# A change to a kernel

A Trainium2 kernel in raw Bass. Each change is traced through the code before it is run; then its result is given, and at the end why.

## The inputs

From the reference program:

~~~python
D_MODEL = 1024
BATCH = 1
SEQ = 512
DEPTH = 1
CHUNK = 64
RET_HEADS = 4
RET_QK_DIM = 256
RET_V_DIM = 256
RET_QK = RET_HEADS * RET_QK_DIM
RET_V = RET_HEADS * RET_V_DIM
POOL_WINDOWS = (2, 4, 8, 16)
POOL_GROUPS = 4
POOL_GROUP_DIM = 256
POOL_WIDTH = POOL_GROUPS * POOL_GROUP_DIM
N_BRANCH = 2
IN_WIDTH = 2 * RET_QK + 2 * RET_V + POOL_WIDTH + N_BRANCH * D_MODEL
D_FF = 2816
ROPE_BASE = 10000.0
NORM_EPS = 1e-6
FFN_RES_WEIGHT = 0.5
D_MIX = D_MODEL
D_CONV = D_MIX // 2
CONV_GROUPS = 8
CONV_GROUP_DIM = D_CONV // CONV_GROUPS
CONV_WIDTH = 3
GDN_HEADS = 4
GDN_HEAD_DIM = (D_MIX - D_CONV) // GDN_HEADS
GDN_WIDTH = GDN_HEADS * GDN_HEAD_DIM
GDN_CONV_WIDTH = 4
GDN_CHUNK = 64
D_IN_PROJ = 3 * D_CONV + 4 * GDN_WIDTH + 2 * GDN_HEADS
_drawn_inputs = setup_inputs
def setup_inputs(seed=0):
    out = dict(first_inputs(seed))
    for name, value in second_inputs(seed + 1).items():
        if name != "x":
            out[name + "_2"] = value
    return out
def setup_inputs(seed=0):
    import zlib
    import numpy as np
    out = dict(_drawn_inputs(seed))
    spreads = {}
    factors = {'norm_ffn1': 3.792,
     'norm_mix': 2.679,
     'gate_bias': 8.0,
     'pool_scale': 4.948,
     'norm_ffn2': 5.662,
     'gdn_dt_bias_2': 64.0,
     'gdn_out_norm_2': 3.844,
     'ffn2_norm_2': 3.477,
     'gdn_A_log_2': 8.0}
    for name, (base, spread) in spreads.items():
        noise = np.random.default_rng([zlib.crc32(name.encode()), seed]).standard_normal(out[name].shape)
        drawn = base * np.exp(spread * noise) if base else spread * noise
        out[name] = __import__('jax').numpy.asarray(drawn.astype(out[name].dtype))
    for name, factor in factors.items():
        out[name] = (out[name] * factor).astype(out[name].dtype)
    return out
~~~

## The kernel

This version passes the check below. Parts that the changes do not touch are left out, as marked.

~~~python
from contextlib import ExitStack
import numpy as np
import concourse.bass as bass
from concourse import mybir
F32 = mybir.dt.float32
F32R = mybir.dt.float32r
ALU = mybir.AluOpType
ACT = mybir.ActivationFunctionType
P = 128
S = 512
D = 1024
KD = D // P
# ... lines 13 to 15 left out
NT = S // P
# ... lines 17 to 21 left out
HI_SLOTS = 4
# ... lines 23 to 25 left out
TILES = 8
# ... lines 27 to 59 left out
OUT_SEQ, OUT_END = [], []
# ... lines 61 to 85 left out
    after, _free[slot] = _free[slot], NB
# ... lines 87 to 126 left out
ONCE = ("rows", "kk", "qk", "turnl", "turna", "ks", "qs", "vn", "su", "av", "turno", "kn", "ka", "lb", "qsum", "turnk", "turnv",
        "csum", "chi", "clo", "sqq", "kc", "ve", "exp", "lt", "at", "ya", "yb", "vnc", "oq", "osq", "ort", "oh", "csq", "crt",
# ... lines 129 to 162 left out
BANKED = ("ab", "turnab", "cum", "turnk", "turnv", "rows", "kk", "qk", "turnl", "turna", "turnx", "first", "second",
# ... lines 164 to 168 left out
RING = {job: int(bank) for job, bank in zip([job for job in PE_ORDER if job[0] in BANKED and job not in
                                             [("ab", (part,)) for part in range(1, 4)]], BANKS)}
VEC = {}
NV = 0
# ... lines 173 to 184 left out
LANES = NT // 2
# ... lines 186 to 198 left out
def build(nc, weights, x_t, vectors, const0, const1, const2, out):
    with ExitStack() as ctx:
# ... lines 201 to 211 left out
        at = 0
        h, at = sbuf_at("h", at, [KD, S])
        x_hi, at = sbuf_at("x_hi", at, [KD, S], F32R)
        x_lo, at = sbuf_at("x_lo", at, [KD, S], F32R)
        wide = 4 * TILES * P
        w_at = [at + i * wide for i in range(4)]
        at += 4 * wide
        w_hi, at = sbuf_at("w_hi", at, [HI_SLOTS, TILES * P], F32R)
        square_r, _ = sbuf_at("square_r", at, [2, S], F32R)
        square, at = sbuf_at("square", at, [2, S])
        sumsq, at = sbuf_at("sumsq", at, [S])
        root, at = sbuf_at("root", at, [8])
        inv, at = sbuf_at("inv", at, [8])
        rstd, at = sbuf_at("rstd", at, [S])
        vec, at = sbuf_at("vec", at, [NV])
        cst, at = sbuf_at("cst", at, [NC0])
        rtok, at = sbuf_at("rtok", at, [8])
        w_ab, at = sbuf_at("w_ab", at, [KD, 16], F32R)
        ones_r, at = sbuf_at("ones_r", at, [P], F32R)
        gain3, at = sbuf_at("gain3", at, [KD])
        arena = (at + 2047) // 2048 * 2048
# ... lines 233 to 255 left out
        qk, a = sbuf_at("qk", half, [4, S])
# ... lines 257 to 261 left out
        v_tok, a = sbuf_at("v_tok", a, [NT, D])
        mix_hi, a = sbuf_at("mix_hi", a, [KD, S], F32R)
        mix_lo, a = sbuf_at("mix_lo", a, [KD, S], F32R)
        p_raw, b = sbuf_at("p_raw", a, [2, PADP + S])
        p_sum, b = sbuf_at("p_sum", b, [2, PADP + S])
        p_out, pool_end = sbuf_at("p_out", b, [2, S])
        scored, b = sbuf_at("scored", a, [S + 384 + 256 + 128])
        rot, b = sbuf_at("rot", b, [4, S])
        m_tmp, b = sbuf_at("m_tmp", max(pool_end, b), [2, S])
        m_sig, b = sbuf_at("m_sig", b, [2, S])
        assert b == MIX_END
        k1c, b = sbuf_at("k1c", b, [NC1])
        final_hi, _ = sbuf_at("final_hi", arena, [4, S], F32R)
        pair_lt, _ = sbuf_at("pair_lt", arena + 2 * 4 * S, [LANES, S])
        pair_y, _ = sbuf_at("pair_y", arena + 4 * 4 * S, [LANES, S])
        pair_v, _ = sbuf_at("pair_v", arena + 6 * 4 * S, [LANES, S])
        final_lo, a = sbuf_at("final_lo", arena + 4 * 4 * S, [4, S], F32R)
        k_t, a = sbuf_at("k_t", a, [HEADS, S])
        q_t, a = sbuf_at("q_t", a, [HEADS, S])
        pair_x, _ = sbuf_at("pair_x", a, [LANES, S])
        pair_p, _ = sbuf_at("pair_p", a + 2 * 4 * S, [LANES, S])
        z_t, a = sbuf_at("z_t", a, [HEADS, S])
        lower_x, a = sbuf_at("lower_x", a, [HEADS, S])
        gdn_hi, _ = sbuf_at("gdn_hi", a, [HEADS, S], F32R)
        y_inv_t, a = sbuf_at("y_inv_t", a, [HEADS, S])
        gdn_lo, _ = sbuf_at("gdn_lo", a, [HEADS, S], F32R)
        decay_a, a = sbuf_at("decay_a", a, [HEADS, S])
        level_mp, a = sbuf_at("level_mp", a, [HEADS, S])
        v_tk, a = sbuf_at("v_tk", a, [NT, HEADS, W2])
        k_tk, a = sbuf_at("k_tk", a, [NT - 1, HEADS, W2])
        c_raw, a = sbuf_at("c_raw", a, [2, 4 + S])
        c_acc, a = sbuf_at("c_acc", a, [2, S])
        c_gate_r, _ = sbuf_at("c_gate_r", a, [2, S], F32R)
        c_gate, a = sbuf_at("c_gate", a, [2, S])
        c_y, a = sbuf_at("c_y", a, [2, S])
        v_t = c_y
        group_r, _ = sbuf_at("group_r", a + 4 * C_GROUP, [P], F32R)
        k2c, a = sbuf_at("k2c", a, [NC2])
        small, a = sbuf_at("small", a, [24 * 16])
        rstd2, a = sbuf_at("rstd2", a, [S])
        eps_t, a = sbuf_at("eps_t", a, [S])
        assert a <= LIMIT
        state = sumsq[:, :].rearrange("p (h n) -> p h n", h=HEADS)
        def chunk(t, c):
            return t[:, :, c * P:(c + 1) * P]
        accs = ctx.enter_context(nc.psum_tensor("accs", [P, 4, S], F32))
        sums = ctx.enter_context(nc.psum_tensor("sums", [P, S], F32))
# ... lines 309 to 314 stand in the diff
        eps, one = cst[:, C_EPS:C_EPS + 1], cst[:, C_ONE:C_ONE + 1]
        def vcol(name, j, n=1):
            return vec[:, VEC[name] + j:VEC[name] + j + n]
        def gain_of(r, m):
            return gain3[:, m:m + 1] if r == 3 else vcol(GAIN[r], m)
        SMALL = ["g", "beta", "z", "nz", "u", "w", "lnw", "eq", "d", "cum", "total", "e_cum", "e_left", "e_total",
                 "neg_a", "ab4", "nk", "n2", "beta_n", "beta_n2", "read", "e_q", "msq"]
        def sm(name):
            i = 16 * SMALL.index(name)
            return small[:, i:i + 16]
        def per_head(name, c):
            i = 16 * SMALL.index(name) + 4 * c
            return small[:, i:i + 4].unsqueeze(2).to_broadcast([P, HEADS, P])
        def halves(t, odd, lane):
            return t[:, odd::2, 2 * lane * P:2 * (lane + 1) * P]
        def pair_of(t, lane):
            return t[:, lane, :].rearrange("p (h n) -> p h n", h=HEADS)
        def two(t, lane):
            return t[:, lane, :].rearrange("p (h n) -> p h n", h=2)
        def over_heads(column):
            return k2c[:, column:column + P].unsqueeze(1).to_broadcast([P, HEADS, P])
        ident_h = cst[:, C_IDENT:C_IDENT + P].unsqueeze(1).to_broadcast([P, HEADS, P])
        def bank_h(bank):
            return bank[:, :].rearrange("p (h n) -> p h n", h=HEADS)
        def scored_at(i):
            return i * S - P * (i * (i - 1) // 2)
        x_loaded = [sem(f"x_loaded{i}") for i in range(len(X_PARTS))]
        cleared = sem("cleared")
        w_summed = sem("w_summed")
        x_mixed = sem("x_mixed")
        b22_done = sem("b22_done")
        xm_hi_done = sem("xm_hi_done")
        xm_done = sem("xm_done")
        w_begun = sem("w_begun")
        w_split_begun = sem("w_split_begun")
        quad = sem("quad")
        f_acted = sem("f_acted")
        tile_done = sem("tile_done")
        h_added = sem("h_added")
        tables_loaded = sem("tables_loaded")
        cst_loaded = sem("cst_loaded")
        k1_loaded = sem("k1_loaded")
        k2_loaded = sem("k2_loaded")
        loaded = [sem(f"loaded{i}") for i in range(BUFFERS)]
        hi_split = sem("hi_split")
        lo_split = sem("lo_split")
        block_done = sem("block_done")
# ... lines 362 to 389 left out
        scores_done = sem("scores_done")
        weighted = sem("weighted")
        av_done = sem("av_done")
        ret_copied = sem("ret_copied")
# ... lines 394 to 496 left out
            SPLIT[name] = len(SPLIT)
        GAIN = ["norm_ffn1", "norm_mix", "norm_ffn2", "ffn1_norm_2", "mix_norm_2", "ffn2_norm_2", None]
        FFN_NORM = [0, 2, 3, 5]
        END = {"block": block_done, "tile": tile_done}
        def made(d, name):
            return 7 * SEVEN[d] + ["u2", "c11", "u3", "c22", "c21", "c12", "gate"].index(name) + 1
        def made_before(d, name):
            return made(max(e for e in SEVEN if e < d), name)
        def hid_of(d):
            first = 2 * (d % sum(HALVES) - (HALVES[0] if d % sum(HALVES) >= HALVES[0] else 0))
            return slice(first, first + 2)
        block = ctx.enter_context(nc.Block())
        @block.sync
        def _(sp):
            def load(i):
                slot, after = LOADS[i]
                if after >= 0:
                    sp.wait_ge(block_done, after + 1)
                sp.dma_start(w_raw[slot][:, :], weights[i]).then_inc(loaded[slot], 16)
            sp.dma_start(w_raw[RAW[0]][:, 0:BEGIN], weights[0][:, 0:BEGIN]).then_inc(w_begun, 16)
            sp.dma_start(vec[:, :], vectors).then_inc(tables_loaded, 16)
            sp.dma_start(w_raw[RAW[0]][:, BEGIN:], weights[0][:, BEGIN:]).then_inc(loaded[RAW[0]], 16)
            for i, (begin, end) in enumerate(X_PARTS):
                if i >= 2:
                    sp.dma_start(h[:, begin:end, :], x_t[:, begin:end, :]).then_inc(x_loaded[i], 16)
            for i in range(1, NLOADS):
                load(i)
                if i == 1:
                    sp.dma_start(cst[:, :], const0).then_inc(cst_loaded, 16)
            for t in range(2):
                half = slice(t * S // 2, (t + 1) * S // 2)
                for i, m in enumerate(LAST_ORDER):
                    if m in POOL_LAST:
                        sp.wait_ge(h_final, KD + len(POOL_LAST) * t + POOL_LAST.index(m) + 1)
                    else:
                        sp.wait_ge(y_ready, len(DVE_LAST) * t + DVE_LAST.index(m) + 1)
                    sp.dma_start(out[:, m, half], h[:, m, half]).then_inc(stored, 16)
            sp.wait_ge(stored, 2 * 16 * KD)
        @block.tensor
        def _(pe):
            def product(n, j, bank, hi, lo, start, stop, read_between=False):
                w = slice(j * P, (j + 1) * P)
                pe.matmul(bank, w_hi[:, n % HI_SLOTS, w], hi, start=start, stop=False, skip_group_check=read_between)
                pe.matmul(bank, w_hi[:, n % HI_SLOTS, w], lo, start=False, stop=False, skip_group_check=read_between)
                return pe.matmul(bank, w_lo[LO[n]][:, w], hi, start=False, stop=stop, skip_group_check=read_between)
            def take_block(n):
                pe.wait_ge(lo_split, n + 1)
# ... lines 544 to 550 stand in the diff
                    if tiles:
                        pe.wait_ge(tiles, k + 1)
# ... lines 553 to 560 stand in the diff
                if SUM[name]:
                    pe.wait_ge(rooted, SUM[name])
                if name == "ret0":
                    pe.wait_ge(tok_copied, 1)
                if name == "norm5":
                    pe.wait_ge(factors, FACTOR["e_q"])
                for i, source in enumerate(sources):
                    last = pe.matmul(sums[:, :], ones, source, start=i == 0, stop=i == len(sources) - 1)
                last.then_inc(summed, 1)
            def split_sum(name, pair=None):
                pair = square_r if pair is None else pair
                if SPLIT[name] == 0:
                    pe.wait_ge(rounded, 1)
                pe.wait_ge(sum_lo, SPLIT[name] + 1)
                if SUM[name]:
                    pe.wait_ge(rooted, SUM[name])
                if name == "ret0":
                    pe.wait_ge(tok_copied, 1)
                if name == "norm5":
                    pe.wait_ge(factors, FACTOR["e_q"])
                pe.matmul(sums[:, :], ones_r[:, :], pair[:, 1, :], start=True, stop=False)
                pe.matmul(sums[:, :], ones_r[:, :], pair[:, 0, :], start=False, stop=True).then_inc(summed, 1)
            def token_turn(name):
                pe.wait_ge(normed, WIDE[name] + 1)
                for t in range(NT):
                    last = pe.transpose(sums[:, t:t + 1], rstd[0:1, t * P:(t + 1) * P], ident[0:1, 0:1])
                last.then_inc(tok_turned, 1)
            def operands(i, k):
                even, odd = 2 * k, 2 * k + 1
                if i == P1:
                    return x_hi[:, even, t1], x_lo[:, even, t1]
                if i == P2:
                    return x_hi[:, odd, t1], x_lo[:, odd, t1]
                if i == P3:
                    return x_hi[:, odd, t2], x_lo[:, odd, t2]
                x = {P6: T2, P7: U3, P5: U1, P4: U4}[i]
                return xm_hi[:, k, x, :], xm_lo[:, k, x, :]
            def quadrants(f, d, n0, drain):
                for i in range(7):
                    n = n0 + i
                    take_block(n)
                    if i == P1:
                        pe.wait_ge(*((drained, drain - 2) if drain else (quad, made(d - 1, "c11"))))
                        bank = r_a
                    if i == P6:
                        pe.wait_ge(*((drained, drain) if drain else (quad, made(d - 1, "c21"))))
                        bank = r_b
# ... lines 608 to 623 left out
                    for u in range(2):
                        for k in range(KD // 2):
                            if i == P6 and u == 0 and d % sum(HALVES) == NPLAIN[f]:
                                pe.wait_ge(xm_done, 4 * f + k + 1)
                            hi, lo = operands(i, k)
                            last = product(n, 4 * u + k, bank[:, u, :], hi, lo, i in (P1, P6, P5) and k == 0,
                                           k == KD // 2 - 1, read_between=True)
                    last.then_inc(block_done, 1)
            def plain_first(f, n, a):
                r = FFN_NORM[f]
                for k in range(KD):
# ... lines 635 to 640 left out
                    last = product(n, k, acc[0], x_hi[:, k, :], x_lo[:, k, :], k == 0, k == KD - 1)
                last.then_inc(block_done, 1)
                dense(n + 1, a + 1, x_hi, x_lo, middle=(lambda: split_sum(f"norm{r}")) if f else None,
                      at={1: 2, 2: 1, 3: 4}.get(f, 0))
# ... lines 645 to 650 left out
                dense(n + 2, a + 2, x_hi, x_lo, middle=second_sum, at=0 if f else 3)
                dense(n + 3, a + 3, x_hi, x_lo)
            def out_tiles(f, p):
                first, out0, ds = FIRST[f"ffn{f}_out{p}"], OUT0[f"ffn{f}_out{p}"], [x[0] for x in doubles(f, p)]
                for g, (m, k) in enumerate(OUT_SEQ[p]):
# ... lines 656 to 662 left out
                    if k == 0:
                        if m < 2:
                            pe.wait_ge(quad, made(ds[-1], "c11"))
                        elif m < 4:
# ... lines 667 to 674 left out
                    elif g == OUT_END[p][m]:
                        last.then_inc(tile_done, 1)
            def ffn(f):
                for p in range(2):
                    drain = OUT0[f"ffn{f}_in{p}"]
                    for i, (d, n0, plain) in enumerate(doubles(f, p)):
                        if plain and i == 0:
                            plain_first(f, n0, drain)
                        elif plain:
                            for b in range(4):
                                dense(n0 + b, drain + b, x_hi, x_lo)
# ... lines 686 to 699 left out
            def last_spread(t):
                pe.wait_ge(tail_dve, TAIL_DVE["inverse", t])
                for bank in (mixb[t], mixb[2]):
# ... lines 703 to 723 left out
            def gated_mix(phase, hi, lo):
                first, out0 = FIRST[phase], OUT0[phase]
                for j, (kind, m) in enumerate(GATED):
                    if kind == "gate":
                        if phase == "ret_up" and m == 0:
                            tail = f"ret{HEADS - 1}"
                            dense(first, out0, x_hi, x_lo, middle=lambda: split_sum(tail), at=4)
                        else:
                            dense(first + j, out0 + j, x_hi, x_lo)
                    else:
                        if m == 0 and phase == "pool_up":
                            pe.wait_ge(drained, OUT0["pool_mix"] + 8)
                        dense(first + j, out0 + j, hi, lo, tiles=mix_done if m == 0 and phase == "ret_up" else None)
            emptied = {}
            ring = [acc[2], acc[3]] + mixb
            def take(job, semaphore, value):
                at = RING[job]
                if at in emptied:
                    pe.wait_ge(*emptied[at])
                elif at < 2:
                    pe.wait_ge(drained, OUT0["gdn"])
                emptied[at] = (semaphore, value)
                return ring[at]
            def piece(i):
# ... lines 748 to 751 left out
                if j < MIX2:
                    o, kk, last_kk = j, k, KD - 1
                    hi, lo = x_hi[:, k, :], x_lo[:, k, :]
                    if j == 0:
                        pe.wait_ge(x_done, KD * 4 + k + 1)
                else:
                    o, kk, last_kk = MIX2 + 2 * (j - MIX2) + k // 4, k % 4, 3
                    hi, lo = final_hi[:, kk, :], final_lo[:, 3 - kk, :]
# ... lines 760 to 763 left out
                last = product(n + j, k, acc[o % 2][:, :], hi, lo, kk == 0, kk == last_kk)
                if k == KD - 1:
                    last.then_inc(block_done, 1)
                elif kk == last_kk:
# ... lines 768 to 772 left out
            def ab(part):
# ... lines 774 to 778 left out
                for k in (2 * part, 2 * part + 1):
                    pe.matmul(bank[0:16, :], w_ab[:, k, :], x_hi[:, k, :], start=k == 0, stop=False)
                    last = pe.matmul(bank[0:16, :], w_ab[:, k, :], x_lo[:, k, :], start=False, stop=k == KD - 1)
                if part == 3:
                    last.then_inc(ab_done, 1)
            def turn_ab(i):
                bank = take(("turnab", (0,)), ab_ready, 1)
                pe.wait_ge(ab_copied, 1)
                for t in range(NT):
# ... lines 788 to 795 left out
            def q_sum(hd):
# ... lines 797 to 799 left out
                for t in range(NT):
# ... lines 801 to 804 left out
            def turn_k(hd):
                bank = take(("turnk", (hd,)), k_copied, hd + 1)
                pe.wait_ge(silu_done, SILU_OF[f"k{hd}"] + 1)
                for t in range(NT - 1):
                    last = pe.transpose(bank[:, t * P:(t + 1) * P], k_t[:, hd, t * P:(t + 1) * P], ident)
                last.then_inc(k_turned, 1)
            def turn_v(hd):
                bank = take(("turnv", (hd,)), v_scaled, hd + 1)
                pe.wait_ge(silu_done, SILU_OF[f"v{hd}"] + 1)
                for t in range(NT):
# ... lines 815 to 830 left out
            def query_products(c):
                t = slice(c * P, (c + 1) * P)
                bank = take(("qk", (c,)), a_done, c + 1)
# ... lines 834 to 928 left out
            stages = dict(d=piece, norm=norm_four, tok=token_four, ab=ab, turnab=turn_ab, cum=cum, qsum=q_sum,
                          turnk=turn_k, turnv=turn_v, rows=rows, kk=key_products, qk=query_products, turnl=turn_l,
# ... lines 931 to 937 left out
            for k in range(KD):
# ... lines 939 to 942 left out
                last = product(n, k, acc[a % 4][:, :], x_hi[:, k, :], x_lo[:, k, :], k == 0, k == KD - 1)
            last.then_inc(block_done, 1)
            for j in range(1, 4):
                dense(n + j, a + j, x_hi, x_lo, middle=(lambda: split_sum("norm1")) if j == 1 else None, at=0)
                if j == 2:
                    token_turn("norm1")
            def values(half):
                n, a = FIRST[("v", "v2")[half]], OUT0[("v", "v2")[half]]
                for part in range(4):
                    b = n + part
                    take_block(b)
                    for kk in range(2):
                        k = 2 * part + kk
                        w = slice(kk * S, (kk + 1) * S)
                        for t in range(NT):
                            x = slice(t * P, (t + 1) * P)
                            if k == 0:
                                take_bank(a + t)
                            pe.matmul(acc[t][:, :], x_hi[:, k, x], w_hi[:, b % HI_SLOTS, w], start=k == 0, stop=False)
                            pe.matmul(acc[t][:, :], x_lo[:, k, x], w_hi[:, b % HI_SLOTS, w], start=False, stop=False)
                            last = pe.matmul(acc[t][:, :], x_hi[:, k, x], w_lo[LO[b]][:, w], start=False,
                                             stop=k == KD - 1)
                            if k == KD - 1 and t < NT - 1:
                                last.then_inc(v_bank, 1)
                    last.then_inc(block_done, 1)
            values(0)
            for j in range(4):
                dense(FIRST["pool_in2"] + j, OUT0["pool_in2"] + j, x_hi, x_lo)
            values(1)
            n, a = FIRST["pool_mix"], OUT0["pool_mix"]
            for g in range(4):
                pe.wait_ge(pooled_done, 2 * g + 2)
                take_block(n + g)
                for m in range(2):
                    take_bank(a + 2 * g + m)
                    for k in range(2):
                        last = product(n + g, 2 * k + m, acc[(a + 2 * g + m) % 4][:, :],
                                       pooled_hi[:, 2 * g + k, :], pooled_lo[:, 2 * g + k, :], k == 0, k == 1)
                last.then_inc(block_done, 1)
            gated_mix("pool_up", mix_hi, mix_lo)
            n, a = FIRST["heads"], OUT0["heads"]
            for hd in range(HEADS):
                b, o = n + 6 * hd, a + 6 * hd
                for j in range(2):
                    dense(b + j, o + j, x_hi, x_lo)
                if hd:
                    split_sum(f"ret{hd - 1}")
# ... lines 990 to 1019 stand in the diff
                    last.then_inc(av_done, 1)
            gated_mix("ret_up", mix_hi, mix_lo)
            n, a = FIRST["mix_out"], OUT0["mix_out"]
            for m, ks in [(0, range(KD - 1)), (1, range(KD - 1)), (0, range(KD - 1, KD)),
                          (1, range(KD - 1, KD))] + [(m, range(KD)) for m in range(2, KD)]:
                if ks[0] == 0:
                    take_block(n + m)
                    take_bank(a + m)
                for k in ks:
                    if m == 0:
                        pe.wait_ge(merged_done, k + 1)
                    last = product(n + m, k, acc[(a + m) % 4][:, :], merged_hi[:, k, :], merged_lo[:, k, :],
                                   k == 0, k == KD - 1)
                if ks[-1] == KD - 1:
                    last.then_inc(block_done, 1)
            ffn(1)
            ffn(2)
            for stage, args in PE_ORDER:
                stages[stage](*args)
            n, a = FIRST["mix2_out"], OUT0["mix2_out"]
            for m in range(KD):
                if m % 2 == 0:
                    take_block(n + m // 2)
                if m < 2:
                    pe.wait_ge(drained, a + m - 1)
                elif m < 4:
                    pe.wait_ge(*emptied[m - 2])
                else:
                    take_bank(a + m)
                for i in range(HEADS):
                    if m == 0:
                        pe.wait_ge(o_split, NT)
                    last = product(n + m // 2, 4 * (m % 2) + i, acc[(a + m) % 4][:, :], gdn_hi[:, i, :],
                                   gdn_lo[:, i, :], i == 0, i == HEADS - 1)
                last.then_inc(block_done if m % 2 else half_done, 1)
            ffn(3)
        @block.scalar
        def _(act):
            def split(n):
                if n >= NB:
                    return
                if n >= HI_SLOTS:
                    act.wait_ge(block_done, n - HI_SLOTS + 1)
                if n in DOUBLE_AT:
                    d, i = DOUBLE_AT[n]
                    if i in (P1, P2, P4):
                        slot, count = LOADED[d, {P1: "a11", P2: "a12", P4: "a22"}[i]]
                        act.wait_ge(loaded[slot], 16 * count)
                    else:
                        act.wait_ge(w_summed, 4 * SEVEN[d] + {P7: 1, P6: 2, P3: 3, P5: 4}[i])
                else:
                    slot, count = LOADED[n]
                    act.wait_ge(loaded[slot], 16 * count)
                act.activation(w_hi[:, n % HI_SLOTS, :], w_raw[RAW[n]][:, :], ACT.Copy).then_inc(hi_split, 1)
# ... lines 1074 to 1088 left out
            def residual(r, m, ready):
# ... lines 1090 to 1094 left out
                act.activation(x_hi[:, m, :], h[:, m, :], ACT.Copy, scale=gain_of(r, m)).then_inc(x_hi_done, 1)
# ... lines 1096 to 1102 left out
            def last_tile():
# ... lines 1104 to 1115 left out
                def copy_half(t):
                    act.wait_ge(tail_pe, TAIL_PE["spread2", t])
                    act.activation(rstd[:, halves[t]], mixb[2][:, 0:S // 2], ACT.Copy).then_inc(tail_act, 1)
# ... lines 1119 to 1138 left out
                r = FFN_NORM[f]
                round_norm(r)
                if f:
                    split(n0 + 2)
                split(n0 + 3)
                if f:
                    round_mixed(f, 0)
                split(n0 + 4)
                take_root(f"norm{r}", 1.0 / D, rstd[:, :])
                if f == 0:
                    for j in range(KD // 2):
                        twin(0, j)
                act.wait_ge(drained, a + 1)
                silu_plain(d, 0)
                round_mixed(f, 1 if f else 0)
                act.wait_ge(drained, a + 3)
                silu_plain(d, 1)
                split(n0 + 5)
                round_mixed(f, 2 if f else 1)
            def plain_next(f, d, n0, a):
                split(n0 + 2)
                round_hidden(d - 1)
                round_mixed(f, 3 if f else 2)
                act.wait_ge(drained, a + 1)
                silu_plain(d, 0)
                split(n0 + 3)
                if f == 0:
                    round_mixed(f, 3)
                split(n0 + 4)
                act.wait_ge(drained, a + 3)
                silu_plain(d, 1)
                split(n0 + 5)
            def plain_only(f, d, n0, a):
                r = FFN_NORM[f]
                round_norm(r)
                if f == 2:
                    round_sum("norm3b", sumsq2[:, :], sq2_summed, KD, square2_r)
                split(n0 + 2)
                if f == 2:
                    take_root("norm3", 1.0 / D, r_one[:, :])
                split(n0 + 3)
                round_mixed(f, 3)
                split(n0 + 4)
                if f != 2:
                    take_root(f"norm{r}", 1.0 / D, rstd[:, :])
                if f == 2:
                    act.wait_ge(h_chain, 2)
# ... lines 1186 to 1194 stand in the diff
                    for i, (d, n0, plain) in enumerate(doubles(f, p)):
                        a = OUT0[f"ffn{f}_in{p}"] + 4 * i
                        if plain:
                            (plain_next if i else plain_first if NPLAIN[f] == 2 else plain_only)(f, d, n0, a)
                            continue
                        if i == (0 if p else NPLAIN[f]):
                            split(n0 + P2)
                        act.wait_ge(block_done, n0 + P1 + 1)
                        if SEVEN[d]:
                            act.wait_ge(quad, made_before(d, "c21"))
                        act.activation(f_s[:, :, :], r_a, ACT.Copy).then_inc(f_acted, 1)
                        split(n0 + P7)
                        if i:
                            round_hidden(d - 1)
                        split(n0 + P5)
                        split(n0 + P4)
                        split(n0 + P3)
                        split(n0 + 7)
                        split(n0 + 8)
                        split(n0 + 9)
                        act.wait_ge(quad, made(d, "gate"))
                        act.activation(f_gate[:, :, :], f_gate[:, :, :], ACT.Silu).then_inc(f_acted, 1)
                    first = FIRST[f"ffn{f}_out{p}"]
                    for u in range(2 * HALVES[p]):
                        if u:
                            split(first + u + LEAD)
                        else:
                            round_hidden(d)
                        if p:
                            for m in range(KD):
                                if OUT_END[p][m] // 8 == u:
                                    if after == 6 and m == KD - 1:
                                        last_tile()
                                    else:
                                        residual(after, m, (h_added, 16 * f + 8 + m + 1))
                                        if after == 3:
                                            early_round(2, m)
            def round_hidden(d):
                if d in SEVEN:
                    act.wait_ge(hid_done, HID_COUNT[d] - 1)
                else:
                    act.wait_ge(drained, OUT0[f"ffn{d // sum(HALVES)}_in0"] + 4 * (d % sum(HALVES)) + 4)
                act.activation(hid_hi[:, hid_of(d), :], hid_f[:, hid_of(d), :], ACT.Copy).then_inc(hid_hi_done, 1)
            def gated_mix(phase, sig0):
                first, out0 = FIRST[phase], OUT0[phase]
                branch = 0 if phase == "ret_up" else 1
                for j, (kind, m) in enumerate(GATED):
# ... lines 1242 to 1251 left out
                    elif phase == "ret_up":
# ... lines 1253 to 1265 left out
            for i, (begin, end) in enumerate(X_PARTS):
                act.wait_ge(x_loaded[i], 16)
                for m in range(begin, end):
                    act.activation(x_hi[:, m, :], h[:, m, :], ACT.Copy, scale=vcol("norm_ffn1", m)).then_inc(x_hi_done, 1)
# ... lines 1270 to 1304 left out
            for hd in range(HEADS):
# ... lines 1306 to 1319 left out
                for e in range(2):
# ... lines 1321 to 1323 left out
                    bank = mixb[2] if e == 0 else mixb[0]
                    act.activation(r_raw[:, e, :], bank[:, :], ACT.Copy)
                    act.activation(square[:, e, :], bank[:, :], ACT.Square).then_inc(ret_copied, 1)
# ... lines 1327 to 1338 left out
            ring = [acc[2], acc[3]] + mixb
# ... lines 1340 to 1388 left out
            def key_root(i):
                act.wait_ge(k_norm2, NT)
# ... lines 1391 to 1397 left out
            def key_copy(hd):
                act.wait_ge(k_turned, hd + 1)
                act.activation(k_tk[:, :, hd, :], bank_of("turnk", hd)[:, 0:NT - 1, :], ACT.Copy).then_inc(k_copied, 1)
# ... lines 1401 to 1462 left out
            stages = dict(w=split_next, nhi=norm_round, nroot=norm_root, abc=ab_copy, abx=ab_functions,
                          cumx=cum_functions, left=left_exp, grp=group_round, sg=silu, ka=key_diagonal, sqq=square_q, rk=key_root,
                          kc=key_copy, exp=decay_exp, at=scores_turned, vnc=new_copy, tp=first_tap,
# ... lines 1466 to 1474 left out
            for m in range(KD):
                act.wait_ge(drained, a + m + 1)
                act.activation(x_hi[:, m, :], h[:, m, :], ACT.Copy, scale=vcol("ffn2_norm_2", m)).then_inc(x_hi_done, 1)
# ... lines 1478 to 1487 left out
        def _(dve):
# ... lines 1489 to 1513 left out
            def split(n):
                if n >= NB:
                    return
                dve.wait_ge(hi_split, n + 1)
                if n in DOUBLE_AT:
                    d, i = DOUBLE_AT[n]
                    if i == P6 and FREED[d, "lo6"] >= 0:
                        dve.wait_ge(block_done, FREED[d, "lo6"] + 1)
                dve.tensor_tensor(w_lo[LO[n]][:, :], w_raw[RAW[n]][:, :], w_hi[:, n % HI_SLOTS, :].bitcast(F32),
                                  ALU.subtract).then_inc(lo_split, 1)
# ... lines 1524 to 1572 left out
            def rest_of(r, m):
                dve.wait_ge(x_hi_done, KD * r + m + 1)
                dve.scalar_tensor_tensor(x_lo[:, m, :], h[:, m, :], gain_of(r, m), x_hi[:, m, :].bitcast(F32),
# ... lines 1576 to 1595 left out
            def add_ret(hd):
                dve.wait_ge(ret_copied, 2 * hd + 2)
# ... lines 1598 to 1601 left out
            def last_tile():
# ... lines 1603 to 1612 left out
                def scaled(t, tiles):
                    half = slice(t * S // 2, (t + 1) * S // 2)
                    dve.wait_ge(tail_pe, TAIL_PE["spread", t])
                    for i in tiles:
                        dve.wait_ge(y_scaled, i + 1 if i < m else KD + t)
                        dve.tensor_tensor(h[:, i, half], mixb[t][:, 0:S // 2], h[:, i, half], ALU.mult).then_inc(y_ready, 1)
# ... lines 1619 to 1854 left out
            for b in range(16):
# ... lines 1856 to 1871 left out
                elif b % 4 == 3:
                    for t in range(NT):
                        if t < NT - 1:
                            dve.wait_ge(v_bank, (NT - 1) * half + t + 1)
# ... lines 1876 to 1883 left out
                split(n + g + LEAD)
                for m in range(2):
                    j = 2 * g + m
                    dve.wait_ge(mix_hi_done, j + 1)
                    dve.scalar_tensor_tensor(mix_lo[:, j, :], acc[(a + j) % 4][:, :], vcol("pool_scale", j),
                                             mix_hi[:, j, :].bitcast(F32), ALU.mult, ALU.subtract).then_inc(drained, 1)
            gated_mix("pool_up", 0)
            n, a = FIRST["heads"], OUT0["heads"]
            dve.wait_ge(k1_loaded, 16)
            cos, sin = k1c[:, C_COS:C_COS + S], k1c[:, C_SIN:C_SIN + S]
            step(dve.tensor_tensor(cos, cos, rstd[:, :], ALU.mult))
            step(dve.tensor_tensor(sin, sin, rstd[:, :], ALU.mult))
            for hd in range(HEADS):
                b, o = n + 6 * hd, a + 6 * hd
                def rotate(pair):
                    w = 2 * hd + pair
                    split(b + 2 * pair + LEAD)
                    split(b + 2 * pair + 1 + LEAD)
                    if hd and pair == 0:
                        add_ret(hd - 1)
                        rest_ret(hd - 1)
                    dve.wait_ge(block_done, b + 2 * pair + 2)
                    first, second = (acc[(o + 2 * pair + i) % 4][:, :] for i in range(2))
                    if w:
                        dve.wait_ge(rotated, 2 * w)
                    dve.tensor_tensor(rot[:, 0, :], first, cos, ALU.mult)
                    dve.tensor_tensor(rot[:, 1, :], second, sin, ALU.mult)
                    dve.tensor_tensor(rot[:, 2, :], first, sin, ALU.mult).then_inc(drained, 1)
                    dve.tensor_tensor(rot[:, 3, :], second, cos, ALU.mult).then_inc(drained, 1)
                rotate(0)
                if hd:
                    ret_tail_inverse(hd - 1)
                rotate(1)
                if hd:
                    ret_tail_norm(hd - 1)
                for e in range(2):
                    split(b + 4 + e + LEAD)
                    if hd and e == 0:
                        ret_tail_split(hd - 1)
                    dve.wait_ge(block_done, b + 4 + e + 1)
                    if hd:
                        dve.wait_ge(g_ready, 2 * hd - 1 + e)
                    else:
                        dve.wait_ge(m_sig_done, 8)
                    dve.tensor_tensor(m_tmp[:, e, :], acc[(o + 4 + e) % 4][:, :], rstd[:, :],
                                      ALU.mult).then_inc(drained, 1)
                    if e == 0:
# ... lines 1931 to 1939 stand in the diff
            n, a = FIRST["mix_out"], OUT0["mix_out"]
            for m in range(KD):
                prepare(n + m + LEAD)
                dve.wait_ge(block_done, n + m + 1)
                dve.tensor_tensor(h[:, m, :], acc[(a + m) % 4][:, :], h[:, m, :], ALU.add).then_inc(drained, 1)
                early_mix(1, m)
                rest_of(2, m)
                add_square(2, m)
            dve.wait_ge(rounded, 2)
            dve.tensor_tensor(w_ab[:, :, 8:16], vcol("w_ab", 0, 64).rearrange("p (k n) -> p k n", k=KD),
                              w_ab[:, :, 0:8].bitcast(F32), ALU.subtract).then_inc(factors, 1)
            ffn(1)
            ffn(2)
            n, a = FIRST["gdn"], OUT0["gdn"]
            ring = [acc[2], acc[3]] + mixb
            def bank_of(stage, *args):
                return bank_h(ring[RING[stage, args]])
            def split_next(i):
                split(n + i + LEAD)
            def norm_rest(i):
                rest_norm(4)
            def norm_inverse(i):
                dve.wait_ge(rooted, SUM["norm4"] + 1)
                dve.reciprocal(rstd[:, :], eps_t[:, :]).then_inc(normed, 1)
                dve.wait_ge(normed, WIDE["norm4"] + 1)
            def norm_square(i):
                step(dve.tensor_tensor(rstd2[:, :], rstd[:, :], rstd[:, :], ALU.mult))
                step(dve.scalar_tensor_tensor(eps_t[:, :], eps_t[:, :], EPS, eps_t[:, :], ALU.mult, ALU.mult))
            def four_token_inverse(i):
                token_copy(1)
            token = rtok[:, 0:4].unsqueeze(2).to_broadcast([P, NT, HEADS])
            def ch(name):
                return sm(name).rearrange("p (c n) -> p c n", c=NT)
            def ab_inputs(i):
                dve.wait_ge(ab_done, 2)
                inputs = ring[RING["turnab", (0,)]][:, 0:64].rearrange("p (c n) -> p c n", c=NT)
                dve.tensor_copy(ch("beta"), inputs[:, :, 8:12])
                step(dve.tensor_copy(ch("z"), inputs[:, :, 12:16]))
                dve.tensor_tensor(ch("beta"), inputs[:, :, 0:4], ch("beta"), ALU.add)
                step(dve.tensor_tensor(ch("z"), inputs[:, :, 4:8], ch("z"), ALU.add))
                dve.tensor_tensor(ch("beta"), ch("beta"), token, ALU.mult)
                step(dve.tensor_tensor(ch("z"), ch("z"), token, ALU.mult))
                step(dve.tensor_tensor(ch("z"), ch("z"),
                                       vcol("dt_bias", 0, 4).unsqueeze(1).to_broadcast([P, NT, HEADS]), ALU.add))
                dve.scalar_tensor_tensor(sm("nz"), sm("z"), -1.0, sm("z"), ALU.mult,
                                         ALU.min).then_inc(ab_ready, 1)
            def log_decay(i):
# ... lines 1987 to 1996 left out
                dve.tensor_tensor(ch("g"), ch("lnw"),
                                  sm("neg_a")[:, 0:4].unsqueeze(1).to_broadcast([P, NT, HEADS]),
# ... lines 1999 to 2014 left out
            def evacuate(j):
# ... lines 2016 to 2024 left out
                elif kind == "z":
# ... lines 2026 to 2028 left out
                elif kind == "c":
# ... lines 2030 to 2033 left out
                elif kind == "h":
# ... lines 2035 to 2088 left out
            def scores(c):
                dve.wait_ge(qk_done, c + 1)
                dve.wait_ge(l_raw, c + 1)
                dve.tensor_tensor(chunk(decay_a, c), bank_of("qk", c), chunk(decay_a, c), ALU.mult).then_inc(a_done, 1)
# ... lines 2093 to 2130 left out
            def value_scale(hd):
                dve.wait_ge(v_turned, hd + 1)
                dve.wait_ge(factors, FACTOR["keys"])
                bank = ring[RING["turnv", (hd,)]][:, :].rearrange("p (c n) -> p c n", c=NT)
                scale = ch("beta_n")[:, :, hd].unsqueeze(2).to_broadcast([P, NT, W2])
# ... lines 2136 to 2215 left out
            stages = dict(w=split_next, nlo=norm_rest, ninv=norm_inverse, nsq=norm_square, tinv=four_token_inverse, abi=ab_inputs, logd=log_decay, left=left,
                          nk=key_scale, eq=query_eps, ev=evacuate, taps=taps, mg=merge, rows=rows, ld=lower, kn=diagonal, lb=lower_scale, la=scores,
# ... lines 2218 to 2238 left out
        def _(pool):
# ... lines 2240 to 2268 left out
            for j in range(8):
                g, u = j // 2, j % 2
                pool.wait_ge(drained, OUT0[("pool_in", "pool_in2")[j // 4]] + j % 4 + 1)
                src, width, to = p_raw[:, u, :], 1, 0
                while width < POOL[g]:
                    step(pool.tensor_tensor(p_sum[:, to, PADP:], src[:, PADP:], src[:, PADP - width:PADP + S - width],
                                            ALU.add))
                    src, width, to = p_sum[:, to, :], 2 * width, 1 - to
# ... lines 2277 to 2288 left out
            for hd in range(HEADS):
                o = a + 6 * hd
                for pair in range(2):
                    pool.wait_ge(drained, o + 2 * pair + 1)
                    pool.tensor_tensor(qk[:, 2 * pair, :], rot[:, 0, :], rot[:, 1, :], ALU.subtract).then_inc(rotated, 1)
                    pool.wait_ge(drained, o + 2 * pair + 2)
                    pool.tensor_tensor(qk[:, 2 * pair + 1, :], rot[:, 2, :], rot[:, 3, :], ALU.add).then_inc(rotated, 1)
# ... lines 2296 to 2329 left out
def _ffn_blocks(w_in, w_out, plain):
    w_in, w_out = _blocks(w_in), _blocks(w_out)
    for p in range(2):
# ... lines 2333 to 2339 left out
        tiles = np.stack([w_out[m, :, k0 + k] for m, k in OUT_SEQ[p]])
        yield tiles.reshape(nk, TILES, P, P).transpose(0, 2, 1, 3)
# ... lines 2342 to 2391 left out
    for hd in range(HEADS):
# ... lines 2393 to 2420 left out
~~~

## The check

Each version is built for the chip and then run in the instruction-level simulator with its race detector on. The run must end, and the outputs must be finite and agree with the reference within bounds. A version can fail by a data race, a semaphore race, a deadlock, NaN or inf, wrong values, a read of memory that it has not written, or a refusal by the build. The simulator fills memory that was never written with NaN and refuses most reads of bytes that still belong to an earlier tile. The race detector takes semaphore waits and drains, with what follows from them, as order. Queue order serves between TensorE's matmuls and transposes, except in the row-tile case below; on another engine it does not order a compute instruction's write after an earlier compute instruction's read, whatever the distance. It also counts as data races, when nothing orders them, two engines on one PSUM bank and 32-partition quadrant, reads included; two matmuls from different row tiles of one tiling mode into one bank and quadrant; and two Pool instructions in which different Q7 cores both read or both write the same 16 partitions, the cores being counted from each operand's start partition. A wait on an engine's compute instruction covers its earlier compute instructions. Most reads of SBUF or PSUM bytes last written under another tensor's name are refused, padding included.

## Change 1, to the kernel above

~~~diff
--- before.py
+++ after.py
@@ -309,6 +309,10 @@
         mixbs = ctx.enter_context(nc.psum_tensor("mixbs", [P, 3, S], F32))
         acc = [accs[:, i, :] for i in range(4)]
         mixb = [mixbs[:, i, :] for i in range(3)]
+        def score_bank(i):
+            if i < 2:
+                return mixb[i][:, 0:S - i * P]
+            return mixb[2][:, (i - 2) * 2 * P:(i - 2) * 2 * P + S - i * P]
         r_a, r_b, r_c = accs[:, 0:2, 0:S // 2], accs[:, 2:4, 0:S // 2], mixbs[:, 0:2, 0:S // 2]
         t1, t2 = slice(0, S // 2), slice(S // 2, S)
         ones, ident = cst[:, C_ONES:C_ONES + P], cst[:, C_IDENT:C_IDENT + P]
@@ -544,7 +548,7 @@
             def take_bank(a):
                 if a >= 4:
                     pe.wait_ge(drained, a - 3)
-            def dense(n, a, hi, lo, middle=None, tiles=None, at=3, later=None):
+            def dense(n, a, hi, lo, middle=None, tiles=None, at=3):
                 take_block(n)
                 take_bank(a)
                 for k in range(KD):
@@ -553,8 +557,6 @@
                     last = product(n, k, acc[a % 4][:, :], hi[:, k, :], lo[:, k, :], k == 0, k == KD - 1)
                     if k == at and middle:
                         middle()
-                    if k == 4 and later:
-                        later()
                 last.then_inc(block_done, 1)
             def norm_sum(name, sources, wait, value):
                 pe.wait_ge(wait, value)
@@ -990,30 +992,23 @@
                 for j in range(2, 5):
                     dense(b + j, o + j, x_hi, x_lo)
                 def scores(i):
-                    if i >= 2:
-                        pe.wait_ge(weighted, 4 * hd + i - 1)
-                    elif hd:
+                    if hd:
                         pe.wait_ge(ret_copied, 2 * hd)
                     for d in range(2):
-                        last = pe.matmul(mixb[i % 2][:, 0:S - i * P], qk[:, 2 + d, i * P:(i + 1) * P],
+                        last = pe.matmul(score_bank(i), qk[:, 2 + d, i * P:(i + 1) * P],
                                          qk[:, d, i * P:S], start=d == 0, stop=d == 1)
                     last.then_inc(scores_done, 1)
-                def later_scores():
-                    scores(2)
-                    scores(3)
-                def early_scores():
+                def all_scores():
                     pe.wait_ge(rotated, 4 * (hd + 1))
-                    scores(0)
-                    scores(1)
-                dense(b + 5, o + 5, x_hi, x_lo, middle=early_scores, later=later_scores, at=0)
+                    for i in range(NT):
+                        scores(i)
+                dense(b + 5, o + 5, x_hi, x_lo, middle=all_scores, at=0)
                 for e in range(2):
-                    if e == 0 and hd:
-                        pe.wait_ge(ret_copied, 2 * hd - 1)
+                    if e == 0:
+                        pe.wait_ge(weighted, 4 * (hd + 1))
                     bank = mixb[2] if e == 0 else mixb[0]
                     col = hd * DK + e * P
                     for i in range(NT):
-                        if e == 0:
-                            pe.wait_ge(weighted, 4 * hd + i + 1)
                         off = scored_at(i)
                         last = pe.matmul(bank[:, i * P:S], v_tok[:, i, col:col + P], scored[:, off:off + S - i * P],
                                          start=i == 0, stop=i == NT - 1)
@@ -1186,9 +1181,9 @@
                     act.activation(rstd[:, :], rstd[:, :], ACT.Sqrt).then_inc(rooted, 1)
                 act.wait_ge(drained, a + 1)
                 silu_plain(d, 0)
+                split(n0 + 5)
                 act.wait_ge(drained, a + 3)
                 silu_plain(d, 1)
-                split(n0 + 5)
             def ffn(f):
                 after = [1, 3, 4, 6][f]
                 for p in range(2):
@@ -1931,9 +1926,9 @@
                         if hd:
                             dve.wait_ge(av_done, 2 * hd)
                         for i in range(NT):
-                            dve.wait_ge(scores_done, 4 * hd + i + 1)
+                            dve.wait_ge(scores_done, 4 * hd + (i + 1 if i < 2 else NT))
                             off, width = scored_at(i), S - i * P
-                            dve.tensor_tensor(scored[:, off:off + width], mixb[i % 2][:, 0:width],
+                            dve.tensor_tensor(scored[:, off:off + width], score_bank(i),
                                               k1c[:, C_DECAY + hd * S:C_DECAY + hd * S + width],
                                               ALU.mult).then_inc(weighted, 1)
             gated_mix("ret_up", 16)
~~~

### Trace

1. Hunks in order.
 - New helper `score_bank(i)`: views of PSUM `mixb[0]`, `mixb[1]`, and for i = 2, 3 two parts of `mixb[2]`.
 - `dense` loses its `later` argument and the call at `k == 4`.
 - PE head loop: all four score groups are issued in one `middle` at k = 0. The waits on `weighted` inside `scores(i)` go, and `ret_copied >= 2*hd` now applies to every i. The AV part waits once on `weighted >= 4*(hd+1)` and loses its `ret_copied >= 2*hd-1` wait.
 - ACT `plain_only`: `split(n0 + 5)` moves ahead of `act.wait_ge(drained, a + 3)` and `silu_plain(d, 1)`.
 - DVE head loop: waits on `scores_done` become 4hd+1, 4hd+2, 4hd+4, 4hd+4, and the operand is `score_bank(i)`.

2. Shapes of `score_bank`. i=0 gives `mixb[0][:, 0:512]`. i=1 gives `mixb[1][:, 0:384]`. i=2 gives `mixb[2][:, 0:256]`. i=3 starts at (3-2)*256 = 256 and ends at 256+512-384 = 384. The two parts of `mixb[2]` are disjoint and stay in one 2 KiB bank. The moving operand `qk[:, d, i*P:S]` has 512, 384, 256 and 128 columns, equal to the outputs. The DVE destination `scored[:, off:off+width]` has the same widths, and the `k1c` slice too. DVE has one PSUM input per instruction, which is legal.

3. Do groups 2 and 3 in one bank damage each other? `scores(2)` runs d=0 with start and d=1 with stop; only then does `scores(3)` start, and its start clears bits over the whole bank. The Trainium skill's PSUM page states that `first_mm` clears the bits, not the data, so columns 0:256 keep their finished sums. No later matmul adds to group 2: the next writer is AV with `start=i == 0` over `bank[:, 0:512]`. The groups never overlap in time, since matmuls complete in program order. The sums survive.

4. Can DVE read `mixb[2]` while PE still writes it? For i=2, hd=0 the wait is `scores_done, 4*0 + NT` = 4, reached only by the last matmul of `scores(3)`. For hd=1 it is 8, for hd=3 it is 16; each head adds exactly four. With the old value 3, DVE would have met the group-3 write in the same bank, but the new value excludes that. For i=0 (value 4hd+1), PE may be writing `mixb[1]` or `mixb[2]` while DVE reads `mixb[0]`: different banks. For i=1 (4hd+2), PE is in `mixb[2]` while DVE reads `mixb[1]`. No shared bank.

5. Can AV overwrite scores not yet read? AV e=0 writes `mixb[2]`, e=1 writes `mixb[0]`. Both come behind `pe.wait_ge(weighted, 4 * (hd + 1))`: 4, 8, 12, 16. `weighted` rises once per DVE multiply, four per head, so at that value all four reads have completed. The same wait covers the RAW on `scored`. Rewriting `scored` for the next head is behind `dve.wait_ge(av_done, 2 * hd)`, unchanged.

6. Can the next head's scores meet ACT reading the AV result? ACT reads `mixb[2]` (e=0) and `mixb[0]` (e=1), each twice, with `.then_inc(ret_copied, 1)` on the second read. After head hd-1 the value is 2*hd. Every `scores(i)` with hd > 0 now waits on `ret_copied, 2 * hd`, including i=2, 3, the new early writers of `mixb[2]`. That value covers the removed 2*hd-1 wait. While ACT reads `mixb[2]` for e=0, PE writes `mixb[0]` for e=1: separate banks. The waits removed from the AV part are all implied.

7. First head, hd=0: in `all_scores` no wait precedes the write to `mixb[2]` besides `rotated >= 4`. Earlier uses of these banks printed are `r_c = mixbs[:, 0:2, ...]`, which are banks 0 and 1 only. The printed uses of `mixb[2]` elsewhere are the ring of the later layer and `last_spread`, both after the heads. Left-out lines could hold another earlier use; none is printed. Bank 2 is therefore untouched before, as far as shown.

8. `mixb[1]` for the next head: `scores(1)` of head hd+1 writes it after PE has passed `weighted >= 4*(hd+1)` in AV of head hd, so DVE's read is done. Ordered.

9. `qk` reuse by Pool. Pool's write for head hd+1 waits on `drained` counts raised by DVE's next `rotate(0)`, which follows DVE's own waits on `scores_done >= 4hd+4`. All eight score matmuls of head hd have read `qk` by then. The old last wait had the same value, so the chain holds.

10. Deadlock in the head loop? PE in `all_scores` needs `rotated` 4(hd+1), from Pool after DVE's rotations, which DVE finishes before its e loop, and `ret_copied` 2*hd, from ACT for the earlier head. Neither needs this head's `weighted`. DVE at i=0 needs `scores_done` 4hd+1, which PE issues within block b+5 after its k=0 product. PE then needs `weighted` 4(hd+1) only in AV, and DVE reaches that with `scores_done` alone, `av_done` being from the earlier head. The dependency has become shorter: PE no longer waits on DVE inside the block. No cycle.

11. Accumulation of block b+5 in `acc[(o+5)%4]` is interrupted by matmuls into other banks. Its start fell at k=0 and the later products carry start=False; the score banks are not in `accs`, so its bits are not cleared.

12. `later` removed: no printed caller passes it now. `score_bank` is defined in `build` before the engine functions and reads `mixb`, `S`, `P`. No name is missing in printed lines.

13. ACT `plain_only`: `split(n0+5)` first waits `block_done >= n0+5-4+1 = n0+2`, so block n0+1, the previous holder of that `w_hi` slot, is finished. The order of `hi_split` stays n0+2, n0+3, n0+4, n0+5. No new race on `w_hi`; the silu works on other buffers.

14. Can the moved split wait on something that needs `silu_plain(d, 1)`? With the later order `split(n0+P2)`, P7, P5, P4, P3, 7, 8, 9, the positions are P1=0, P6=1, so after one plain unit of four blocks n0+5 is P6 and waits `w_summed >= 4*SEVEN[d]+2`. Block n0+1 needs its split weights, banks freed earlier and, for the `split_sum` inside it, `sum_lo` and `rooted`. The adder that raises `w_summed` stands in left-out lines. A cycle would need that adder placed behind a consumer of the second silu. The loads come from the sync queue and wait only on `block_done`. Blocks n0 to n0+3 take their banks at `drained` up to a, before any second silu. Nothing printed ties the sum to the silu, but the producer is unseen.

15. Weighing: every PE and DVE bank access in the head loop is ordered by a printed wait. The riskiest new access is DVE's read of `mixb[2][:, 0:256]` beside PE's group 3, closed by `dve.wait_ge(scores_done, 4 * hd + (i + 1 if i < 2 else NT))`; the early write of that bank is closed by `pe.wait_ge(ret_copied, 2 * hd)`. The remaining doubt is a deadlock through the unseen `w_summed` producer. The forecast is a pass.

Verdict before the run: it passes the check (chance of passing: 86 in 100).

### Result

The version passed the check.

## Why change 1 passed

A near version failed with a data race:

~~~text
PsumBankConflict: PSUM bank conflict (core 0): DVE READ(mixbs) and the earlier PE WRITE(mixbs) both use PSUM bank 7, partitions 0-31, and nothing orders them: the earlier instruction is PE instruction #3190 and engine DVE is only synchronized with PE instructions through #3188.
Prior Instruction I-4349 :  PE Matmult out=[dt.float32@mixbs_set+1280:[[1536, 128], [1, 128]]] in=[dt.float32@qk_set+896:[[2048, 128], [1, 128]], dt.float32@qk_set+1920:[[2048, 128], [1, 128]]] start_tensor_calc=False stop_tensor_calc=True tile_size=(128, 128) tile_position=(0, 0)  update:S[scores_done]++1
[cut]
~~~

From that version to this one:

~~~diff
--- before.py
+++ after.py
@@ -1927,5 +1927,5 @@
                             dve.wait_ge(av_done, 2 * hd)
                         for i in range(NT):
-                            dve.wait_ge(scores_done, 4 * hd + i + 1)
+                            dve.wait_ge(scores_done, 4 * hd + (i + 1 if i < 2 else NT))
                             off, width = scored_at(i), S - i * P
                             dve.tensor_tensor(scored[:, off:off + width], score_bank(i),
~~~

The change lets score groups 2 and 3 share `mixb[2]`, at columns 0:256 and 256:384. The easiest place to break is DVE's read of group 2 while TensorE still writes group 3. `dve.wait_ge(scores_done, 4 * hd + (i + 1 if i < 2 else NT))` prevents this: for i = 2 and 3 it demands 4hd + 4, the count given by group 3's last matmul.

The near version waited for `4 * hd + i + 1`, that is 4hd + 3 at i = 2. Its message names the write at `mixbs_set+1280`, 128 wide. Since 1280 = 2*512 + 256, this is group 3 in `mixb[2]`, and `stop_tensor_calc=True` marks its second matmul, #3190. DVE was synchronized only through #3188; with two matmuls per group, that is the end of group 2.

The rule comes from the check and the PSUM skill page: two engines on one bank and quadrant must be ordered, even at disjoint columns. Bits are safe as well: group 3's start clears bits, not group 2's finished data, as that page states. Before AV writes `mixb[2]`, `pe.wait_ge(weighted, 4 * (hd + 1))` covers all four DVE reads.

The trace in hindsight. The forecast was right. Step 4 decided it: it took 4hd + 4 for both groups in `mixb[2]`, and noted that the value 3 would let DVE meet the group-3 write in the same bank, which is what the near version's message shows. Step 7's list of printed uses of `mixb[2]` leaves out ACT's `copy_half` in `last_tile`, which reads that bank; it too comes after the heads. Steps 7 and 14 rested on left-out lines: earlier users of `mixb[2]`, and the producer of `w_summed`. The pass settles both doubts for the simulated run, showing neither an unordered earlier use nor a deadlock; it settles nothing about the chip.

To carry over. When matmul groups that had separate PSUM banks are packed into one, check that each reader on another engine waits for the last matmul issued into that bank before the read, not just for its own group's, even at disjoint columns.
